# A change to a kernel

A Trainium2 kernel in Tile for eight cores. Each change is traced through the code before it is run; then its result is given, and at the end why.

## The inputs

From the reference program:

~~~python
D_MODEL = 1024
BATCH = 1
SEQ = 1024
DEPTH = 1
MEM_LEN = 256
SB_HEADS = 8
SB_HEAD_DIM = D_MODEL // 16
SB_WIDTH = SB_HEADS * SB_HEAD_DIM
SB_BLOCK = 128
RET_HEADS = 4
RET_QK_DIM = D_MODEL // 8
RET_V_DIM = 2 * RET_QK_DIM
RET_QK_WIDTH = RET_HEADS * RET_QK_DIM
RET_V_WIDTH = RET_HEADS * RET_V_DIM
RET_CHUNK = 128
ROPE_BASE = 10000.0
N_BRANCHES = 2
OFF_SB_Q = 0
OFF_SB_K = OFF_SB_Q + SB_WIDTH
OFF_SB_V = OFF_SB_K + SB_WIDTH
OFF_RET_Q = OFF_SB_V + SB_WIDTH
OFF_RET_K = OFF_RET_Q + RET_QK_WIDTH
OFF_RET_V = OFF_RET_K + RET_QK_WIDTH
OFF_RET_G = OFF_RET_V + RET_V_WIDTH
OFF_GATE = OFF_RET_G + RET_V_WIDTH
IN_WIDTH = OFF_GATE + N_BRANCHES * D_MODEL
MEM_HEADS = 4
MEM_HEAD_DIM = D_MODEL // MEM_HEADS
FFN_HIDDEN = -(-8 * D_MODEL // (3 * 256)) * 256
DN_ALPHA = (2.0 * DEPTH) ** 0.25
DN_BETA = (8.0 * DEPTH) ** -0.25
LN_EPS = 1e-5
kernel_name = "hybrid_stickbreak_retention_deepnorm"
_drawn_inputs = setup_float32
def setup_float32(seed: int = 0) -> dict:
    key = jax.random.key(0)
    ks = jax.random.split(key, 24)
    nrm = lambda k, shape: jax.random.normal(k, shape, jnp.float32)
    def dense(k, fan_in, fan_out, scale=1.0):
        return nrm(k, (DEPTH, fan_in, fan_out)) * (fan_in ** -0.5) * scale
    gain = lambda k: 1.0 + 0.02 * nrm(k, (DEPTH, D_MODEL))
    bias = lambda k, n: 0.02 * nrm(k, (DEPTH, n))
    col_scale = jnp.concatenate([
        jnp.ones((OFF_SB_V,), jnp.float32),
        jnp.full((SB_WIDTH,), DN_BETA, jnp.float32),
        jnp.ones((2 * RET_QK_WIDTH,), jnp.float32),
        jnp.full((RET_V_WIDTH,), DN_BETA, jnp.float32),
        jnp.ones((RET_V_WIDTH + N_BRANCHES * D_MODEL,), jnp.float32)])
    mem_kv_scale = jnp.concatenate([jnp.ones((D_MODEL,), jnp.float32),
                                    jnp.full((D_MODEL,), DN_BETA, jnp.float32)])
    return {
        "x": nrm(ks[0], (BATCH, SEQ, D_MODEL)),
        "mem": nrm(ks[1], (BATCH, MEM_LEN, D_MODEL)),
        "w_in": dense(ks[2], D_MODEL, IN_WIDTH) * col_scale,
        "b_gate": bias(ks[3], N_BRANCHES * D_MODEL),
        "w_sb_o": dense(ks[4], SB_WIDTH, D_MODEL),
        "w_ret_o": dense(ks[5], RET_V_WIDTH, D_MODEL),
        "w_mix_o": dense(ks[6], D_MODEL, D_MODEL, DN_BETA),
        "ln1_g": gain(ks[7]),
        "ln1_b": bias(ks[8], D_MODEL),
        "w_mem_q": dense(ks[9], D_MODEL, D_MODEL),
        "w_mem_kv": dense(ks[10], D_MODEL, 2 * D_MODEL) * mem_kv_scale,
        "w_mem_o": dense(ks[11], D_MODEL, D_MODEL, DN_BETA),
        "ln2_g": gain(ks[12]),
        "ln2_b": bias(ks[13], D_MODEL),
        "w_ffn_in": dense(ks[14], D_MODEL, 2 * FFN_HIDDEN, DN_BETA),
        "w_ffn_out": dense(ks[15], FFN_HIDDEN, D_MODEL, DN_BETA),
        "ln3_g": gain(ks[16]),
        "ln3_b": bias(ks[17], D_MODEL),
    }
def setup_float32(seed=0):
    import zlib
    import numpy as np
    out = dict(_drawn_inputs(seed))
    spreads = {}
    factors = {'b_gate': 38.346,
     'ln1_g': 7.769,
     'ln1_b': 8.092,
     'ln2_g': 7.929,
     'ln2_b': 7.542,
     'ln3_g': 8.162,
     'ln3_b': 8.212}
    for name, (base, spread) in spreads.items():
        noise = np.random.default_rng([zlib.crc32(name.encode()), seed]).standard_normal(out[name].shape)
        drawn = base * np.exp(spread * noise) if base else spread * noise
        out[name] = __import__('jax').numpy.asarray(drawn.astype(out[name].dtype))
    for name, factor in factors.items():
        out[name] = (out[name] * factor).astype(out[name].dtype)
    return out
def setup_inputs():
    return {k: jnp.asarray(v).astype(jnp.bfloat16) for k, v in setup_float32(0).items()}
~~~

## The kernel

This version passes the check below.

~~~python
import math
import ml_dtypes
import numpy as np
import concourse.bass as bass
from concourse import mybir
from concourse.libnrt import PhysicalAddress, get_dma_mask_from_physical, logical_to_physical_core_id
BF = mybir.dt.bfloat16
F32 = mybir.dt.float32
ACT = mybir.ActivationFunctionType
ALU = mybir.AluOpType
AX = mybir.AxisListType
ALPHA = 2.0 ** 0.25
EPS = 1e-5
GROUPS = [list(range(8))]
def input_shard_spec():
    return {}
def _chip(arm):
    base = arm.logical - arm.logical % 8
    return arm.logical % 8, [logical_to_physical_core_id(base + r, arm.node_id_4, trn_type="TRN2") for r in range(8)]
def _engines(src, dsts, per):
    free, got = 0xFFFF, {}
    for d in sorted(dsts, key=lambda d: bin(get_dma_mask_from_physical(src, d)).count("1")):
        ok = [e for e in range(16) if (free & get_dma_mask_from_physical(src, d)) >> e & 1][:per]
        assert len(ok) == per
        got[d] = sum(1 << e for e in ok)
        free &= ~got[d]
    return got
def _send_all(tc, cc, sem, pieces_of):
    for arm in tc.SwitchCoreId([mybir.EngineType.Pool]):
        rank, phys = _chip(arm)
        masks = _engines(phys[rank], phys, 2)
        transfers = []
        for r in range(8):
            pa = PhysicalAddress.from_phys(phys[r])
            transfers.append(bass.RemoteDMATransfer(
                dma_engine_mask=masks[phys[r]],
                pieces=[([a], [bass.Dst(b, rid=pa.rid, pnc=pa.pnc, write_sem=sem.sem)]) for a, b in pieces_of(rank, r)],
            ))
        cc.remote_dma_fused(transfers)
def _send_qk(tc, cc, sem, src, dst):
    for arm in tc.SwitchCoreId([mybir.EngineType.Pool]):
        rank, phys = _chip(arm)
        to = [phys[rank], phys[rank ^ 1]]
        masks = _engines(phys[rank], to, 8)
        cc.remote_dma_fused([bass.RemoteDMATransfer(
            dma_engine_mask=masks[d],
            pieces=[([src], [bass.Dst(dst[:, rank % 2, :], rid=PhysicalAddress.from_phys(d).rid, pnc=PhysicalAddress.from_phys(d).pnc, write_sem=sem.sem)])]) for d in to])
    cc.wait_inc(sem, 16, acquire=[dst[:]])
def _send_pair(tc, cc, sem, pieces):
    for arm in tc.SwitchCoreId([mybir.EngineType.Pool]):
        rank, phys = _chip(arm)
        peer = phys[rank ^ 1]
        pa = PhysicalAddress.from_phys(peer)
        cc.remote_dma_fused([bass.RemoteDMATransfer(
            dma_engine_mask=_engines(phys[rank], [peer], 8)[peer],
            pieces=[([a], [bass.Dst(b, rid=pa.rid, pnc=pa.pnc, write_sem=sem.sem)]) for a, b in pieces])])
    cc.wait_inc(sem, 8, acquire=[b for _, b in pieces])
def _consts():
    bf = ml_dtypes.bfloat16
    i = np.arange(128)
    ident = np.eye(128, dtype=np.float32)
    maskneg = np.where(i[None, :] >= i[:, None], -1e30, 0.0)
    mask01 = (i[None, :] >= i[:, None]).astype(np.float32)
    ones = np.ones((128, 128), np.float32)
    misc = np.concatenate([ident, maskneg, ones / 1024, ones / 256, ], 1).astype(bf)
    half = 64
    inv = (1.0 / (np.float32(10000.0) ** (np.arange(half, dtype=np.float32) / np.float32(half)))).astype(np.float32)
    ang = (np.arange(1024, dtype=np.float32)[:, None] * inv[None, :]).astype(np.float32)
    cos = np.cos(ang).T
    sin = np.sin(ang).T
    rope = np.concatenate([np.concatenate([cos, cos], 0), np.concatenate([sin, -sin], 0)], 1).astype(bf)
    lg = np.log1p(-np.exp2(-5.0 - np.arange(4, dtype=np.float64)))
    pos = np.arange(1024, dtype=np.float64)
    ksc = np.exp(lg[:, None] * (512.0 - pos)[None, :]) * (128.0 ** -0.5)
    ksc = ksc.reshape(4, 8, 128).transpose(0, 2, 1).astype(np.float32)
    isc = np.exp(lg[:, None] * (pos - 512.0)[None, :]).astype(bf)
    dec = np.where(mask01 > 0, np.exp(lg[:, None, None] * (i[None, None, :] - i[None, :, None])), 0.0) * (128.0 ** -0.5)
    return misc, rope, ksc, isc, dec.astype(np.float32)
def kernel(tc, ins, outs):
    nc = tc.nc
    out = outs[0]
    misc_np, rope_np, ksc_np, isc_np, dec_np = _consts()
    misc_d = nc.inline_tensor(misc_np, name="c_misc")
    rope_d = nc.inline_tensor(rope_np, name="c_rope")
    ksc_d = nc.inline_tensor(ksc_np, name="c_ksc")
    isc_d = nc.inline_tensor(isc_np, name="c_isc")
    dec_d = nc.inline_tensor(dec_np, name="c_dec")
    PE, AC = mybir.EngineType.PE, mybir.EngineType.Activation
    x = ins["x"][0]
    mem = ins["mem"][0]
    w_in = ins["w_in"][0]
    kt = lambda w: w.rearrange("(k p) c -> p k c", p=128)
    w_in_k = kt(w_in)
    pid = nc.sync.partition_id()
    head2 = pid // 2
    half = pid % 2
    tl = tc.sbuf_pool(name="tl", bufs=1)
    ra = tc.sbuf_pool(name="ringA", bufs=10)
    pp = tc.psum_pool(name="ps", bufs=1)
    with tl as tl, ra as ringA, pp as psp, tc.manual_schedule(engines={PE, AC, mybir.EngineType.SP, mybir.EngineType.Pool}):
        def ps(shape, dt=F32, tag="g", bufs=4):
            return psp.tile(shape, dt, name="ps", tag=tag, bufs=bufs)
        def slot(ring):
            return ring.tile([128, 8, 512], BF, name="wr", tag="wr")
        def load_cols(ring, w_k, c0, n=512):
            t = slot(ring)
            nc.sync.dma_start(out=t[:, :, 0:n], in_=w_k[:, :, c0:c0 + n])
            return t
        def load_after(ins_, load):
            tc.add_manual_dep(load.ins, ins_.ins.name, mybir.DependencyInfo(mybir.DependencyClass.Sync, mybir.DependencyReason.DATA), reason="an exchange first")
        def copy(e, out, in_):
            return nc.scalar.copy(out, in_) if e == "A" else nc.vector.tensor_copy(out, in_)
        def transpose_rows(dst, src, e):
            p = ps([128, 8, 128], BF, "t", 2)
            for k in range(8):
                nc.tensor.transpose(p[:, k, :], src[:, k * 128:(k + 1) * 128], ident)
            return copy(e, dst, p[:])
        def lin1(w, src, mn=4):
            p = ps([128, 4, 128])
            for m in range(mn):
                for k in range(8):
                    nc.tensor.matmul(p[:, m, :], w[:, k, m * 128:(m + 1) * 128], src[:, k, :], start=k == 0, stop=k == 7)
            return p
        def linT(dst_fn, wch, src, kn=8):
            for hf in range(len(wch)):
                p = ps([128, 4, 128])
                for m in range(4):
                    for k in range(kn):
                        nc.tensor.matmul(p[:, m, :], wch[hf][:, k, m * 128:(m + 1) * 128], src[:, k, :], start=k == 0, stop=k == kn - 1)
                dst_fn(hf, p)
        nc.scalar.preload_act_table_set("sigmoid_and_others")
        sbT = tl.tile([128, 4, 128], BF, name="sbT")
        rtT = tl.tile([128, 8, 128], BF, name="rtT")
        kv = tl.tile([128, 8, 512], BF, name="kv")
        gate = tl.tile([128, 16, 128], BF, name="gate")
        sg = tl.tile([128, 8, 128], BF, name="sg")
        xoT = tl.tile([128, 8, 128], BF, name="xoT")
        vT = tl.tile([128, 2], F32, name="vT")
        nbg = tl.tile([128, 1], F32, name="nbg")
        epsc = tl.tile([128, 1], F32, name="epsc")
        nc.gpsimd.memset(epsc[:], EPS)
        epsa = tl.tile([128, 1], F32, name="epsa")
        nc.gpsimd.memset(epsa[:], EPS / ALPHA ** 2)
        ln3 = tl.tile([128, 2, 1024], BF, name="ln3")
        misc = tl.tile([128, 4, 128], BF, name="misc")
        ident, maskneg, mean1024, mean256 = (misc[:, i, :] for i in range(4))
        send_kv = tl.tile([128, 512], BF, name="send_kv")
        IA = 1.0 / ALPHA
        with tc.sbuf_pool(name="p1", bufs=1) as p1:
            wgc = [p1.tile([128, 8, 128], BF, name="wgc%d" % t) for t in range(3)]
            xT = p1.tile([128, 8, 1024], BF, name="xT")
            wsbqk = p1.tile([128, 8, 2, 64], BF, name="wsbqk")
            wvv = p1.tile([128, 8, 192], BF, name="wvv")
            wrqk = p1.tile([128, 8, 128], BF, name="wrqk")
            krow = p1.tile([128, 8, 128], BF, name="krow")
            idle = krow[:, 0:4, :].rearrange("p a b -> p (a b)")
            nc.vector.memset(idle, 0.0)
            pw = ps([128, 512])
            def warm0(n):
                for _ in range(n):
                    nc.tensor.matmul(pw[:], idle[:, 0:128], idle, start=True, stop=True)
            warm0(13)
            def xT_in(r, n):
                nc.sync.dma_start_transpose(out=xT[:, :, r:r + n], in_=x[r:r + n, :])
            xT_in(0, 256)
            pid_a = nc.scalar.partition_id()
            for t in range(2):
                nc.scalar.dma_start(out=wsbqk[:, :, t, :], in_=w_in_k[:, :, bass.ds(pid_a * 64 + t * 512, 64)])
            nc.scalar.dma_start(out=wvv[:, :, 0:64], in_=w_in_k[:, :, bass.ds(pid_a * 64 + 1024, 64)])
            nc.scalar.dma_start(out=wvv[:, :, 64:192], in_=w_in_k[:, :, bass.ds(pid_a * 128 + 2560, 128)])
            nc.sync.dma_start(out=misc[:], in_=misc_d[:, :].rearrange("p (a b) -> p a b", b=128))
            xT_in(256, 256)
            xT_in(512, 256)
            xT_in(768, 256)
            nc.sync.dma_start(out=wrqk[:], in_=w_in_k[:, :, bass.ds(head2 * 128 + half * 512 + 1536, 128)])
            rope = p1.tile([128, 2, 1024], BF, name="rope")
            nc.sync.dma_start(out=rope[:], in_=rope_d[:, :].rearrange("p (a b) -> p a b", a=2))
            nc.sync.dma_start_transpose(out=xoT[:], in_=x[bass.ds(pid * 128, 128), :])
            mslot = slot(ringA)
            wmkv = mslot[:, 0:4, :].rearrange("p a b -> p (a b)").rearrange("p (k t c) -> p k t c", k=8, t=2)
            memT = mslot[:, 4:8, :].rearrange("p a b -> p (a b)").rearrange("p (k c) -> p k c", k=8)
            nc.sync.dma_start_transpose(out=memT, in_=mem[:, :])
            w_mkv_k = kt(ins["w_mem_kv"][0])
            for t in range(2):
                nc.sync.dma_start(out=wmkv[:, :, t, :], in_=w_mkv_k[:, :, bass.ds(pid * 128 + t * 1024, 128)])
            isc = p1.tile([128, 1024], BF, name="isc")
            nc.sync.dma_start(out=isc[:], in_=isc_d[bass.ds(head2, 1), :].broadcast_to([128, 1024]))
            dec = p1.tile([128, 128], F32, name="dec")
            nc.sync.dma_start(out=dec[:], in_=dec_d[bass.ds(head2, 1), :, :].rearrange("o p c -> (o p) c"))
            ksc = p1.tile([128, 8], F32, name="ksc")
            nc.sync.dma_start(out=ksc[:], in_=ksc_d[bass.ds(head2, 1), :, :].rearrange("o p c -> (o p) c"))
            def load_gc(t):
                return nc.sync.dma_start(out=wgc[t][:], in_=w_in_k[:, :, bass.ds(pid * 128 + 3584 + t * 1024, 128)])
            load_gc(0)
            load_gc(1)
            vecs = tl.tile([2, 128], BF, name="vecs")
            nc.sync.dma_start(out=vecs[0:2, :], in_=ins["b_gate"][0].rearrange("(t a b) -> t a b", t=2, b=128)[:, bass.ds(pid, 1), :].rearrange("t o b -> (t o) b"))
            qT = p1.tile([128, 1024], BF, name="qT")
            kT = p1.tile([128, 1024], BF, name="kT")
            nc.gpsimd.memset(qT[64:128, :], 0.0)
            nc.gpsimd.memset(kT[64:128, :], 0.0)
            vsb = p1.tile([128, 8, 64], BF, name="vsb")
            vrt = p1.tile([128, 8, 128], BF, name="vrt")
            def QK(r, n):
                p = ps([128, 512])
                for k in range(8):
                    nc.tensor.matmul(p[:, 0:n], wsbqk[:, k, :, :], xT[:, k, r:r + n], start=k == 0, stop=k == 7)
                nc.vector.tensor_scalar(qT[0:64, r:r + n], p[0:64, 0:n], 0.125, None, ALU.mult)
                nc.scalar.copy(kT[0:64, r:r + n], p[64:128, 0:n])
            def VV(r):
                p = ps([128, 2, 256])
                for j in range(2):
                    for k in range(8):
                        nc.tensor.matmul(p[:, j, 0:192], xT[:, k, (r + j) * 128:(r + j + 1) * 128], wvv[:, k, :], start=k == 0, stop=k == 7)
                nc.vector.tensor_copy(vsb[:, r:r + 2, :], p[:, :, 0:64])
                nc.scalar.copy(vrt[:, r:r + 2, :], p[:, :, 64:192])
            send_sb = p1.tile([64, 8, 128], BF, name="send_sb")
            send_rt = p1.tile([128, 8, 128], BF, name="send_rt")
            send_g = p1.tile([128, 3, 1024], BF, name="send_g")
            send_qk = p1.tile([128, 1024], BF, name="send_qk")
            W, WT = {}, {}
            def Z(i):
                K = (i + 1) * 128
                beta = p1.tile([128, 1024], BF, name="beta", bufs=3)
                rem = p1.tile([128, 1024], F32, name="rem", bufs=3)
                for c in range(0, K, 512):
                    n = min(512, K - c)
                    last = c + n == K
                    p = ps([128, 512], F32, "z", 2)
                    nc.tensor.matmul(p[:, 0:n], qT[:, i * 128:(i + 1) * 128], kT[:, c:c + n], start=True, stop=not last)
                    if last:
                        nc.tensor.matmul(p[:, n - 128:n], ident, maskneg, start=False, stop=True)
                    nc.scalar.activation(rem[:, c:c + n], p[:, 0:n], ACT.Sigmoid, scale=-1.0)
                    nc.scalar.activation(beta[:, c:c + n], p[:, 0:n], ACT.Sigmoid)
                R = p1.tile([128, 1024], BF, name="R", bufs=3)
                nc.gpsimd.memset(R[:, K - 1:K], 1.0)
                nc.vector.tensor_tensor_scan(R[:, K - 2::-1], rem[:, K - 1:0:-1], rem[:, K - 1:0:-1], 1.0, ALU.mult, ALU.min)
                if i < 4 or i > 5:
                    nc.gpsimd.tensor_tensor(beta[:, 0:K], beta[:, 0:K], R[:, 0:K], ALU.mult)
                else:
                    nc.vector.tensor_tensor(beta[:, 0:K], beta[:, 0:K], R[:, 0:K], ALU.mult)
                W[i] = beta
            def T(i, e):
                p = ps([128, 8, 128], BF, "t", 2)
                for j in range(i + 1):
                    nc.tensor.transpose(p[:, j, :], W[i][:, j * 128:(j + 1) * 128], ident)
                wT = p1.tile([128, 8, 128], BF, name="wT", bufs=2)
                WT[i] = wT
                return copy(e, wT[:, 0:i + 1, :], p[:, 0:i + 1, :])
            def PV(i):
                po = ps([64, 128])
                for j in range(i + 1):
                    nc.tensor.matmul(po[:], vsb[:, j, :], WT[i][:, j, :], start=j == 0, stop=j == i)
                nc.vector.tensor_copy(send_sb[:, i, :], po[:])
            rqk = p1.tile([128, 2, 1024], BF, name="rqk")
            rq, rk = rqk[:, 0, :], rqk[:, 1, :]
            rqs = p1.tile([128, 1024], BF, name="rqs")
            def RP(c):
                sl = slice(c * 512, (c + 1) * 512)
                p = ps([128, 512])
                for k in range(8):
                    nc.tensor.matmul(p[:], wrqk[:, k, :], xT[:, k, sl], start=k == 0, stop=k == 7)
                raw = p1.tile([128, 512], BF, name="rraw", bufs=2)
                nc.scalar.copy(raw[:], p[:])
                ta = p1.tile([128, 512], BF, name="ra", bufs=2)
                tb = p1.tile([128, 512], BF, name="rb", bufs=2)
                nc.vector.tensor_tensor(tb[0:64, :], raw[64:128, :], rope[64:128, 1, sl], ALU.mult)
                nc.vector.tensor_tensor(tb[64:128, :], raw[0:64, :], rope[0:64, 1, sl], ALU.mult)
                nc.vector.tensor_tensor(ta[:], raw[:], rope[:, 0, sl], ALU.mult)
                return nc.vector.tensor_tensor(send_qk[:, sl], ta[:], tb[:], ALU.add)
            def RQS():
                nc.vector.tensor_tensor(rqs[:], rq, isc[:], ALU.mult)
            st = p1.tile([128, 8, 128], BF, name="st")
            state = p1.tile([128, 7, 128], BF, name="state")
            def KR():
                p = ps([128, 8, 128], BF, "t", 2)
                for j in range(7):
                    nc.tensor.transpose(p[:, j, :], rk[:, j * 128:(j + 1) * 128], ident)
                nc.vector.tensor_tensor(krow[:, 0:7, :], p[:, 0:7, :], ksc[:, 0:7].unsqueeze(2).broadcast_to([128, 7, 128]), ALU.mult)
            def SD(h):
                p = ps([128, 4, 128])
                for a in range(4):
                    n = h * 4 + a
                    nc.tensor.matmul(p[:, a, :], rk[:, n * 128:(n + 1) * 128], rq[:, n * 128:(n + 1) * 128], start=True, stop=True)
                nc.vector.tensor_tensor(st[:, h * 4:h * 4 + 4, :], p[:], dec[:].unsqueeze(1).broadcast_to([128, 4, 128]), ALU.mult)
            def SN():
                sums = p1.tile([128, 1024], F32, name="rem", bufs=3)
                sn = sums[:].rearrange("p (n c) -> p n c", c=128)
                for h in range(2):
                    ns = range(4) if h == 0 else range(4, 7)
                    p = ps([128, 4, 128])
                    for n in ns:
                        nc.tensor.matmul(p[:, n % 4, :], krow[:, n, :], vrt[:, n, :], start=True, stop=True)
                    for n in ns:
                        if n:
                            nc.vector.tensor_tensor(sn[:, n, :], p[:, n % 4, :], sn[:, n - 1, :], ALU.add)
                        else:
                            nc.vector.tensor_copy(sn[:, 0, :], p[:, 0, :])
                return sn
            def ST(sn):
                nc.scalar.copy(state[:], sn[:, 0:7, :])
            def RO(h):
                p = ps([128, 4, 128])
                for a in range(4):
                    n = h * 4 + a
                    nc.tensor.matmul(p[:, a, :], vrt[:, n, :], st[:, n, :], start=True, stop=n == 0)
                    if n:
                        nc.tensor.matmul(p[:, a, :], state[:, n - 1, :], rqs[:, n * 128:(n + 1) * 128], start=False, stop=True)
                return copy("AV"[h], send_rt[:, h * 4:h * 4 + 4, :], p[:])
            def MK():
                p = ps([128, 512])
                for k in range(8):
                    nc.tensor.matmul(p[:, 0:256], wmkv[:, k, 0, :], memT[:, k, :], start=k == 0, stop=k == 7)
                for m in range(2):
                    for k in range(8):
                        nc.tensor.matmul(p[:, 256 + m * 128:384 + m * 128], memT[:, k, m * 128:(m + 1) * 128], wmkv[:, k, 1, :], start=k == 0, stop=k == 7)
                return nc.scalar.copy(send_kv[:], p[:])
            def VECS():
                pv = ps([128, 64], BF, "t", 2)
                nc.tensor.transpose(pv[:, 0:2], vecs[:], ident[0:2, 0:2])
                nc.vector.tensor_copy(vT[:], pv[:, 0:2])
                nc.vector.tensor_scalar(nbg[:], pv[:, 1:2], -1.0, None, ALU.mult)
            def rstd_of(dst, var, eps):
                nc.scalar.activation(dst, var, ACT.Ln, bias=eps[:])
                nc.scalar.activation(dst, dst, ACT.Exp, scale=-0.5)
            def residual(src, third=None):
                p = [ps([128, 512], F32, "z", 2) for _ in range(2)]
                if third:
                    p = [(p[0], 0, 512), (p[1], 512, 256), (ps([128, 512], F32, third, {"t": 2, "g": 4}[third]), 768, 256)]
                else:
                    p = [(p[0], 0, 512), (p[1], 512, 512)]
                return p
            def residual_mm(p, src, cs):
                for b, c0, n in (p[c] for c in cs):
                    for m in range(n // 128):
                        nc.tensor.matmul(b[:, m * 128:(m + 1) * 128], src[:, c0 // 128 + m, :], ident, start=m == 0, stop=False, skip_group_check=True)
            def head_norm():
                rt2 = p1.tile([128, 8, 128], BF, name="beta", bufs=3)
                nc.vector.tensor_tensor(rt2[:], rtT[:], rtT[:], ALU.mult)
                pm = ps([128, 4, 128])
                pq = ps([128, 4, 128])
                for src, p in ((rtT, pm), (rt2, pq)):
                    for h in range(4):
                        for e in range(2):
                            nc.tensor.matmul(p[:, h, :], mean256, src[:, 2 * h + e, :], start=e == 0, stop=e == 1)
                var = p1.tile([128, 8, 128], F32, name="rem", bufs=3)
                msq = var[:, 4:8, :]
                rs = p1.tile([128, 8, 128], BF, name="R", bufs=3)
                tn = p1.tile([128, 8, 128], BF, name="R", bufs=3)
                e2 = lambda a: a.rearrange("p (h e) c -> p h e c", e=2)
                bc2 = lambda a: a.unsqueeze(2).broadcast_to([128, 2, 2, 128])
                def half_of(hf):
                    h2, h4 = slice(2 * hf, 2 * hf + 2), slice(4 * hf, 4 * hf + 4)
                    nc.scalar.activation(msq[:, h2, :], pm[:, h2, :], ACT.Square)
                    nc.vector.tensor_tensor(var[:, h2, :], pq[:, h2, :], msq[:, h2, :], ALU.subtract)
                    nc.scalar.activation(var[:, h2, :], var[:, h2, :], ACT.Ln, bias=epsc[:])
                    nc.scalar.activation(rs[:, h2, :], var[:, h2, :], ACT.Exp, scale=-0.5)
                    nc.vector.tensor_tensor(e2(tn[:, h4, :]), e2(rtT[:, h4, :]), bc2(pm[:, h2, :]), ALU.subtract)
                    nc.vector.tensor_tensor(tn[:, h4, :], tn[:, h4, :], sg[:, h4, :], ALU.mult)
                    nc.vector.tensor_tensor(e2(rtT[:, h4, :]), e2(tn[:, h4, :]), bc2(rs[:, h2, :]), ALU.mult)
                return half_of
            def GT(t, cs=(0, 1)):
                for c in cs:
                    sl = slice(c * 512, (c + 1) * 512)
                    p = ps([128, 512])
                    for k in range(8):
                        nc.tensor.matmul(p[:], wgc[t][:, k, :], xT[:, k, sl], start=k == 0, stop=k == 7)
                    if t == 2 and c:
                        e = p1.tile([128, 512], F32, name="sgt")
                        nc.scalar.activation(e[:], p[:], ACT.Exp, bias=nbg[:], scale=-1.0)
                        nc.scalar.activation(e[:], e[:], ACT.Ln, bias=1.0)
                        nc.scalar.activation(send_g[:, t, sl], e[:], ACT.Exp, scale=-1.0)
                    elif t:
                        nc.scalar.activation(send_g[:, t, sl], p[:], ACT.Sigmoid, bias=vT[:, t - 1:t])
                    else:
                        e = p1.tile([128, 512], F32, name="sgt")
                        nc.scalar.activation(e[:], p[:], ACT.Sigmoid)
                        nc.vector.tensor_tensor(send_g[:, t, sl], p[:], e[:], ALU.mult)
            QK(0, 256); warm0(1); Z(0); VV(0); QK(256, 256); Z(1); VV(2); Z(2); Z(3); QK(512, 256); T(0, "V"); QK(768, 256); T(1, "A"); VV(4)
            ca = tc.collective(replica_groups=GROUPS, shared_outs=[rqk[:], kv[:], sbT[:], rtT[:], sg[:], gate[:]], sems=6)
            cc = ca.__enter__()
            token = tl.tile([1, 1], F32, name="token")
            def sent():
                return nc.gpsimd.memset(token[:], 0.0)
            rows = lambda r: slice(r * 128, (r + 1) * 128)
            Z(7); PV(0); T(2, "V"); PV(1); T(3, "A"); RP(0); PV(2); Z(6); RP(1)
            _send_qk(tc, cc, cc.sems[2], send_qk[:], rqk)
            load_after(sent(), load_gc(2))
            wsbo_t = slot(ringA)
            wsbo = wsbo_t[:].rearrange("p (k h) c -> p k (h c)", h=2)
            nc.sync.dma_start(out=wsbo, in_=kt(ins["w_sb_o"][0]))
            PV(3); Z(5); VV(6); MK(); T(7, "A"); Z(4); GT(0, (0,)); KR(); RQS(); GT(0, (1,))
            _send_all(tc, cc, cc.sems[3], lambda rank, r: [(send_g[:, 0, rows(r)], sg[:, rank, :])])
            cc.wait_inc(cc.sems[3], 16, acquire=[sg[:]])
            w_ro, w_mix, w_mq, w_mo = (kt(ins[n][0]) for n in ("w_ret_o", "w_mix_o", "w_mem_q", "w_mem_o"))
            wro = [slot(ringA) for i in range(2)]
            load_after(sent(), nc.sync.dma_start(out=wro[0][:], in_=w_ro[:, :, 0:512]))
            nc.sync.dma_start(out=wro[1][:], in_=w_ro[:, :, 512:1024])
            PV(7); sn = SN(); T(6, "A"); SD(0); VECS(); SD(1); GT(1, (0,)); T(5, "A"); PV(6); ST(sn); T(4, "A"); PV(5); RO(0); PV(4); RO(1)
            _send_all(tc, cc, cc.sems[1], lambda rank, r: [
                (send_rt[:, r, :], rtT[:, rank, :]),
                (send_sb[:, r, :], sbT[(rank % 2) * 64:(rank % 2) * 64 + 64, rank // 2, :])])
            cc.wait_inc(cc.sems[1], 16, acquire=[sbT[:], rtT[:]])
            wmix = [slot(ringA) for i in range(2)]
            load_after(sent(), nc.sync.dma_start(out=wmix[0][:], in_=w_mix[:, :, 0:512]))
            GT(1, (1,)); GT(2, (0,))
            _send_all(tc, cc, cc.sems[4], lambda rank, r: [(send_g[:, 1, rows(r)], gate[:, rank, :])])
            cc.wait_inc(cc.sems[4], 16, acquire=[gate[:, 0:8, :]])
            load_after(sent(), nc.sync.dma_start(out=wmix[1][:], in_=w_mix[:, :, 512:1024]))
            nc.scalar.preload_act_table_set("natural_log_exp_and_others")
            px = residual(xoT, "t")
            residual_mm(px, xoT, range(3))
            half_norm = head_norm()
            half_norm(0)
            GT(2, (1,))
            half_norm(1)
            _send_all(tc, cc, cc.sems[5], lambda rank, r: [(send_g[:, 2, rows(r)], gate[:, 8 + rank, :])])
            cc.wait_inc(cc.sems[5], 16, acquire=[gate[:, 8:16, :]])
            _send_all(tc, cc, cc.sems[0], lambda rank, r: [(send_kv[:], kv[:, rank, :])])
            cc.wait_inc(cc.sems[0], 16, acquire=[kv[:]])
            kv_sent = sent()
            ca.__exit__(None, None, None)
        with tc.sbuf_pool(name="tl2", bufs=1, reuse_waits="tile") as tl2, tc.sbuf_pool(name="ringB", bufs=7, reuse_waits="tile") as ringB:
            def a2(name):
                return tl2.tile([128, 8, 128], BF, name=name, tag="a2", bufs=6)
            def f2(name, shape):
                return tl2.tile(shape, F32, name=name, tag="f2" + str(math.prod(shape) // 65536), bufs=3)
            hT = tl2.tile([128, 2, 11, 128], BF, name="hT")
            def load_gb(i):
                g = tl2.tile([128, 1024], BF, name="gain", bufs=2)
                nc.sync.dma_start(out=g[:], in_=ins["ln%d_g" % i][0].partition_broadcast(128))
                b = tl2.tile([8, 128], BF, name="bias", bufs=2)
                nc.sync.dma_start(out=b[:], in_=ins["ln%d_b" % i][0].rearrange("(a b) -> a b", b=128))
                return g, b
            wmq = [slot(ringA) for i in range(2)]
            gb1 = load_gb(1)
            load_after(kv_sent, nc.sync.dma_start(out=wmq[0][:], in_=w_mq[:, :, 0:512]))
            nc.sync.dma_start(out=wmq[1][:], in_=w_mq[:, :, 512:1024])
            wmo = [load_cols(ringA, w_mo, i * 512) for i in range(2)]
            w_fi_k = kt(ins["w_ffn_in"][0])
            order = [ringB] * 7 + [ringA] * 2
            wfi = []
            def load_fi(g):
                n = 256 if g < 5 else 128
                t = slot(order[g])
                wfi.append(t)
                return [nc.sync.dma_start(out=t[:, :, a * n:(a + 1) * n], in_=w_fi_k[:, :, bass.ds(half * 1408 + a * 2816 + g * 256, n)]) for a in range(2)][0]
            gb2 = load_gb(2)
            for g in range(4):
                load_fi(g)
            mi = a2("mi")
            y_sb = tl2.tile([128, 8, 128], F32, name="ysb", tag="f4", bufs=1)
            def sb_out(hf, p):
                ss = slice(hf * 4, hf * 4 + 4)
                if hf == 0:
                    nc.vector.scalar_tensor_tensor(y_sb[:, ss, :], p[:], IA, gate[:, ss, :], ALU.mult, ALU.mult)
                    return
                nc.scalar.activation(y_sb[:, ss, :], p[:], ACT.Copy, scale=IA)
                nc.gpsimd.tensor_tensor(y_sb[:, ss, :], y_sb[:, ss, :], gate[:, ss, :], ALU.mult)
            linT(sb_out, [wsbo[:, :, 0:512], wsbo[:, :, 512:1024]], sbT, kn=4)
            def ret_out(hf, p):
                t = f2("rot", [128, 4, 128])
                for q in range(2):
                    s = slice(q * 2, q * 2 + 2)
                    ss = slice(hf * 4 + q * 2, hf * 4 + q * 2 + 2)
                    nc.vector.scalar_tensor_tensor(t[:, s, :], p[:, s, :], IA, gate[:, 8 + ss.start:8 + ss.stop, :], ALU.mult, ALU.mult)
                    nc.vector.tensor_tensor(mi[:, ss, :], y_sb[:, ss, :], t[:, s, :], ALU.add)
            def warm(n):
                p = ps([128, 512])
                for _ in range(n):
                    nc.tensor.matmul(p[:], ident, misc[:, 0:4, :], start=True, stop=True)
            def rows_mm(p, wch, src, ks, cs=None, last=False):
                for k in ks:
                    for c in cs or range(len(p)):
                        b, c0, n = p[c]
                        nc.tensor.matmul(b[:, 0:n], src[:, k, :], wch[c0 // 512][:, k, c0 % 512:c0 % 512 + n], start=False, stop=last and k == ks[-1], skip_group_check=True)
            def ln_stats(p, st6):
                mv = tl2.tile([128, 2], F32, name="mv")
                nc.vector.bn_aggr(mv[:], st6[:])
                rs = tl2.tile([128, 1], F32, name="rs3")
                rstd_of(rs[:], mv[:, 1:2], epsa)
                return mv, rs
            def rows_ln(dst, p, wch, src, ks, gb):
                st6 = tl2.tile([128, len(p), nc.vector.BN_STATS_DIM], F32, name="st6_%d" % len(p))
                yg = a2("yg")
                yr = yg[:].rearrange("p a b -> p (a b)")
                gain, bias = gb
                for c, (b, c0, n) in enumerate(p):
                    rows_mm(p, wch, src, ks, (c,), True)
                    nc.vector.bn_stats(st6[:, c, :], b[:, 0:n])
                    cs = slice(c0, c0 + n)
                    nc.scalar.copy(yr[:, cs], b[:, 0:n])
                    nc.gpsimd.tensor_tensor(yr[:, cs], yr[:, cs], gain[:, cs], ALU.mult)
                t = [ps([128, 2, 128], F32, *a) for a in (("g", 4), ("z", 2), ("t", 2), ("z", 2))]
                ch = lambda a, k: a[:, k * 128:(k + 1) * 128]
                TORD = (0, 2, 1, 3)
                for q in TORD:
                    for m in range(2):
                        nc.tensor.matmul(t[q][:, m, :], bias[:], ident[0:8, 2 * q + m:2 * q + m + 1].broadcast_to([8, 128]), start=m == 0, stop=False, skip_group_check=True)
                mv, rs = ln_stats(p, st6)
                ds = tl2.tile([128, 128], BF, name="ds")
                im = tl2.tile([128, 128], BF, name="im")
                dm = tl2.tile([128, 128], BF, name="dm")
                nc.vector.tensor_scalar(im[:], ident, mv[:, 0:1], -1.0, ALU.mult, ALU.mult)
                nc.vector.tensor_scalar(ds[:], ident, rs[:, 0:1], None, ALU.mult)
                nc.scalar.activation(dm[:], im[:], ACT.Copy, scale=rs[:, 0:1])
                for q in TORD:
                    for m in range(2):
                        nc.tensor.matmul(t[q][:, m, :], yg[:, 2 * q + m, :], ds[:], start=False, stop=False, skip_group_check=True)
                    for m in range(2):
                        nc.tensor.matmul(t[q][:, m, :], ch(gain, 2 * q + m), dm[:], start=False, stop=True, skip_group_check=True)
                    copy("VVAA"[q], dst[:, 2 * q:2 * q + 2, :], t[q][:])
            KORD = (0, 1, 4, 5, 2, 3, 6, 7)
            def cols_mm(banks, per, w_of, src, after, order=KORD):
                M = len(banks) * per
                for k in order[:4]:
                    for m in range(M):
                        nc.tensor.matmul(banks[m // per][:, m % per, :], w_of(m, k), src[:, k, :], start=k == 0 and m % per == 0, stop=False, skip_group_check=True)
                for m in range(M):
                    for k in order[4:]:
                        nc.tensor.matmul(banks[m // per][:, m % per, :], w_of(m, k), src[:, k, :], start=False, stop=k == order[-1], skip_group_check=True)
                    after(m)
            pr = [ps([128, 4, 128]) for _ in range(2)]
            cols_mm(pr, 4, lambda m, k: wro[m // 4][:, k, (m % 4) * 128:(m % 4 + 1) * 128], rtT, lambda m: ret_out(m // 4, pr[m // 4]) if m % 4 == 3 else None)
            x1T = a2("x1T")
            rows_ln(x1T, px, wmix, mi, range(8), gb1)
            mq = a2("mq")
            P = a2("P")[:].rearrange("p (a b) c -> p a (b c)", b=2)
            pT = a2("pT")[:].rearrange("p (a b) c -> p a b c", b=2)
            oT = a2("oT")
            mx = tl2.tile([128, 4], F32, name="mx")
            nmx = tl2.tile([128, 4], F32, name="nmx")
            sm = tl2.tile([128, 4], F32, name="sm")
            rc = tl2.tile([128, 4], F32, name="rc")
            def scores(h):
                p = ps([128, 256])
                for d in range(2):
                    nc.tensor.matmul(p[:], mq[:, 2 * h + d, :], kv[:, 2 * h + d, 0:256], start=d == 0, stop=d == 1)
                hs = slice(h, h + 1)
                nc.vector.reduce_max(mx[:, hs], p[:], AX.X)
                nc.vector.tensor_scalar(nmx[:, hs], mx[:, hs], -0.0625, None, ALU.mult)
                pe = f2("pe", [128, 256])
                nc.scalar.activation(pe[:], p[:], ACT.Exp, bias=nmx[:, hs], scale=0.0625, accum_out=sm[:, hs])
                nc.vector.reciprocal(rc[:, hs], sm[:, hs])
                nc.vector.tensor_scalar(P[:, h, :], pe[:], rc[:, hs], None, ALU.mult)
            def probs_t(h):
                p = ps([128, 2, 128], BF, "t", 2)
                for m in range(2):
                    nc.tensor.transpose(p[:, m, :], P[:, h, m * 128:(m + 1) * 128], ident)
                copy("VVAA"[h], pT[:, h, :, :], p[:])
            def mem_o(h):
                p = ps([128, 2, 128])
                for e in range(2):
                    for m in range(2):
                        nc.tensor.matmul(p[:, e, :], kv[:, 2 * h + e, 256 + m * 128:384 + m * 128], pT[:, h, m, :], start=m == 0, stop=m == 1)
                if h % 2:
                    nc.scalar.activation(oT[:, 2 * h:2 * h + 2, :], p[:], ACT.Copy, scale=IA)
                else:
                    nc.vector.tensor_scalar(oT[:, 2 * h:2 * h + 2, :], p[:], IA, None, ALU.mult)
            mqp = [ps([128, 2, 128]) for _ in range(4)]
            def mq_out(m):
                if m % 2:
                    copy("AV"[m // 2 % 2], mq[:, m - 1:m + 1, :], mqp[m // 2][:])
                if m in (3, 5):
                    scores((m - 3) // 2)
            cols_mm(mqp, 2, lambda m, k: wmq[m // 4][:, k, (m % 4) * 128:(m % 4 + 1) * 128], x1T, mq_out)
            px = residual(x1T, "g")
            scores(2)
            residual_mm(px, x1T, (0,))
            scores(3)
            probs_t(0)
            residual_mm(px, x1T, (1, 2))
            probs_t(1)
            mem_o(0)
            probs_t(2)
            mem_o(1)
            probs_t(3)
            rows_mm(px, wmo, oT, (0, 1))
            mem_o(2)
            rows_mm(px, wmo, oT, (2,))
            mem_o(3)
            rows_mm(px, wmo, oT, (3, 4))
            x2T = a2("x2T")
            rows_ln(x2T, px, wmo, oT, (5, 6, 7), gb2)
            xpT = a2("xpT")
            got = [tl2.tile([128, 512], BF, name="got%d" % c) for c in range(2)]
            evs = [slot(ringA) for _ in range(2)]
            ev = [evs[c // 2][:].rearrange("p a b -> p (a b)")[:, (c % 2) * 2048:(c % 2 + 1) * 2048].rearrange("p (r f) -> p r f", r=8) for c in range(4)]
            cx = tc.collective(replica_groups=GROUPS, shared_outs=[xpT[:], got[0][:], got[1][:], evs[0][:], evs[1][:]], sems=7)
            cc = cx.__enter__()
            _send_pair(tc, cc, cc.sems[0], [(x2T[:], xpT[:])])
            load_after(sent(), load_fi(4))
            load_fi(5)
            wfo = []
            for g in range(3):
                n = 4 if g < 2 else 3
                t = slot(order[6 + g])
                tv = t[:].rearrange("p (a h) c -> p a (h c)", h=2)
                nc.sync.dma_start(out=tv[:, 0:n, :], in_=ins["w_ffn_out"][0][bass.ds(half * 1408 + g * 512, n * 128), :].rearrange("(k p) c -> p k c", p=128))
                wfo.append(tv)
            nc.sync.dma_start(out=ln3[:, 0, :], in_=ins["ln3_g"][0].partition_broadcast(128))
            nc.sync.dma_start(out=ln3[:, 1, :], in_=ins["ln3_b"][0].partition_broadcast(128))
            def ffn_act(o, g, p, n=2):
                t = tl2.tile([128, 2, 128], F32, name="fsi", bufs=2)
                nc.scalar.activation(t[:, 0:n, :], p[:, 0:n, :], ACT.Silu)
                nc.vector.scalar_tensor_tensor(hT[:, o, 2 * g:2 * g + n, :], t[:, 0:n, :], IA, p[:, n:2 * n, :], ALU.mult, ALU.mult)
            nc.scalar.preload_act_table_set("silu_and_others")
            for o, src in ((0, x2T), (1, xpT)):
                pf = [ps([128, 4, 128]) for _ in range(2)]
                cols_mm(pf, 4, lambda m, k: wfi[m // 4][:, k, (m % 4) * 128:(m % 4 + 1) * 128], src, lambda m: ffn_act(o, m // 4, pf[m // 4]) if m % 4 == 3 else None)
                for g in range(2, 6):
                    ffn_act(o, g, lin1(wfi[g], src, 4 if g < 5 else 2), 2 if g < 5 else 1)
            nc.scalar.preload_act_table_set("natural_log_exp_and_others")
            py = residual(x2T, "t")
            residual_mm(py, x2T, range(3))
            pp_ = [ps([128, 512]) for _ in range(2)]
            part = [tl2.tile([128, 512], BF, name="part%d" % c) for c in range(2)]
            def ffn_out(o, p, ks, first, last):
                b, c0, n = p
                for k in ks:
                    nc.tensor.matmul(b[:, 0:n], hT[:, o, k, :], wfo[k // 4][:, k % 4, c0:c0 + n], start=first and k == 0, stop=last and k == ks[-1], skip_group_check=True)
            for c in range(2):
                ffn_out(1, (pp_[c], c * 512, 512), range(11), True, True)
                cs = slice(c * 512, (c + 1) * 512)
                copy("VA"[c], part[c][:], pp_[c][:])
                _send_pair(tc, cc, cc.sems[1 + c], [(part[c][:], got[c][:])])
            st6 = tl2.tile([128, 4, nc.vector.BN_STATS_DIM], F32, name="st6q")
            Q = [slice(q * 256, q * 256 + 256) for q in range(4)]
            pq_ = lambda q: py[0][0][:, Q[q]] if q < 2 else py[q - 1][0][:, 0:256]
            ffn_out(0, py[0], range(11), False, False)
            for q in (2, 3):
                ffn_out(0, py[q - 1], range(4), False, False)
            nc.tensor.matmul(py[0][0][:], ident, got[0][:], start=False, stop=True, skip_group_check=True)
            for q in range(2):
                nc.vector.bn_stats(st6[:, q, :], pq_(q))
            for q in (2, 3):
                nc.tensor.matmul(pq_(q), ident, got[1][:, Q[q - 2]], start=False, stop=False, skip_group_check=True)
                ffn_out(0, py[q - 1], range(4, 11), False, True)
                nc.vector.bn_stats(st6[:, q, :], pq_(q))
            mv, rs3 = ln_stats(py, st6)
            yo = a2("yo")[:].rearrange("p a b -> p (a b)")
            nmr = tl2.tile([128, 1], F32, name="nmr")
            yz = tl2.tile([128, 256], F32, name="yz")
            nc.vector.scalar_tensor_tensor(yz[:], pq_(0), mv[:, 0:1], ln3[:, 0, Q[0]], ALU.subtract, ALU.mult)
            nc.vector.scalar_tensor_tensor(nmr[:], mv[:, 0:1], -1.0, rs3[:], ALU.mult, ALU.mult)
            nc.vector.scalar_tensor_tensor(yo[:, Q[0]], yz[:], rs3[:, 0:1], ln3[:, 1, Q[0]], ALU.mult, ALU.add)
            for q in (1, 2, 3):
                yn = tl2.tile([128, 256], BF, name="yn", bufs=2)
                nc.scalar.activation(yn[:], pq_(q), ACT.Identity, scale=rs3[:, 0:1], bias=nmr[:, 0:1])
                nc.vector.tensor_tensor(yn[:], yn[:], ln3[:, 0, Q[q]], ALU.mult)
                nc.vector.tensor_tensor(yo[:, Q[q]], yn[:], ln3[:, 1, Q[q]], ALU.add)
            for arm in tc.SwitchCoreId([mybir.EngineType.Pool]):
                rank, phys = _chip(arm)
                if rank == 0:
                    n = sum(bin(get_dma_mask_from_physical(phys[r], phys[0])).count("1") for r in range(1, 8))
                    for c in range(4):
                        cc.wait_inc(cc.sems[3 + c], n, acquire=[ev[c]])
                else:
                    pa = PhysicalAddress.from_phys(phys[0])
                    for c in range(4):
                        cc.remote_dma_fused([bass.RemoteDMATransfer(
                            dma_engine_mask=get_dma_mask_from_physical(phys[rank], phys[0]),
                            pieces=[([yo[:, Q[c]]], [bass.Dst(ev[c][:, rank, :], rid=pa.rid, pnc=pa.pnc, write_sem=cc.sems[3 + c].sem)])])])
            cx.__exit__(None, None, None)
            with tc.If(pid == 0):
                own = lambda c: nc.sync.dma_start(out=out[0, 0:128, Q[c]], in_=yo[:, Q[c]])
                for c in range(3):
                    own(c)
                for c in range(4):
                    nc.sync.dma_start(out=out[0].rearrange("(r p) f -> p r f", p=128)[:, 1:8, Q[c]], in_=ev[c][:, 1:8, :])
                    if c == 0:
                        own(3)
~~~

## The check

Each version is built for the chip and then run in the instruction-level simulator with its race detector on. The run must end, and the outputs must be finite and agree with the reference within bounds. A version can fail by a data race, a semaphore race, a deadlock, NaN or inf, wrong values, a read of memory that it has not written, or a refusal by the build. The simulator fills memory that was never written with NaN and refuses most reads of bytes that still belong to an earlier tile. Tile gives a tile its slot at its first write; tiles of one tag take their slots in the order in which the code first writes them, while other ready work may be reordered; a deadlock over slots is found when the kernel is built. The race detector takes semaphore waits and drains, with what follows from them, as order. Queue order serves between TensorE's matmuls and transposes, except in the row-tile case below; on another engine it does not order a compute instruction's write after an earlier compute instruction's read, whatever the distance. It also counts as data races, when nothing orders them, two engines on one PSUM bank and 32-partition quadrant, reads included; two matmuls from different row tiles of one tiling mode into one bank and quadrant; and two Pool instructions in which different Q7 cores both read or both write the same 16 partitions, the cores being counted from each operand's start partition. A wait on an engine's compute instruction covers its earlier compute instructions. Most reads of SBUF or PSUM bytes last written under another tensor's name are refused, padding included.

## Change 1, to the kernel above

~~~diff
--- before.py
+++ after.py
@@ -480,20 +480,25 @@
                 rs = tl2.tile([128, 1], F32, name="rs3")
                 rstd_of(rs[:], mv[:, 1:2], epsa)
                 return mv, rs
-            def rows_ln(dst, p, wch, src, ks, gb):
+            def rows_ln(dst, p, wch, src, ks0, ks, gb):
                 st6 = tl2.tile([128, len(p), nc.vector.BN_STATS_DIM], F32, name="st6_%d" % len(p))
                 yg = a2("yg")
                 yr = yg[:].rearrange("p a b -> p (a b)")
                 gain, bias = gb
+                def scaled(c):
+                    b, c0, n = p[c]
+                    nc.vector.tensor_tensor(yr[:, c0:c0 + n], b[:, 0:n], gain[:, c0:c0 + n], ALU.mult)
                 for c, (b, c0, n) in enumerate(p):
-                    rows_mm(p, wch, src, ks, (c,), True)
+                    rows_mm(p, wch, src, ks if c else ks0, (c,), True)
                     nc.vector.bn_stats(st6[:, c, :], b[:, 0:n])
-                    cs = slice(c0, c0 + n)
-                    nc.scalar.copy(yr[:, cs], b[:, 0:n])
-                    nc.gpsimd.tensor_tensor(yr[:, cs], yr[:, cs], gain[:, cs], ALU.mult)
-                t = [ps([128, 2, 128], F32, *a) for a in (("g", 4), ("z", 2), ("t", 2), ("z", 2))]
+                    if c == 0:
+                        nc.scalar.copy(yr[:, 0:n], b[:, 0:n])
+                        nc.gpsimd.tensor_tensor(yr[:, 0:n], yr[:, 0:n], gain[:, 0:n], ALU.mult)
+                    if c == 1:
+                        scaled(c)
+                t = [ps([128, 2, 128], F32, *a) for a in (("t", 2), ("z", 2), ("g", 4), ("z", 2))]
                 ch = lambda a, k: a[:, k * 128:(k + 1) * 128]
-                TORD = (0, 2, 1, 3)
+                TORD = (2, 0, 3, 1)
                 for q in TORD:
                     for m in range(2):
                         nc.tensor.matmul(t[q][:, m, :], bias[:], ident[0:8, 2 * q + m:2 * q + m + 1].broadcast_to([8, 128]), start=m == 0, stop=False, skip_group_check=True)
@@ -502,6 +507,7 @@
                 im = tl2.tile([128, 128], BF, name="im")
                 dm = tl2.tile([128, 128], BF, name="dm")
                 nc.vector.tensor_scalar(im[:], ident, mv[:, 0:1], -1.0, ALU.mult, ALU.mult)
+                scaled(2)
                 nc.vector.tensor_scalar(ds[:], ident, rs[:, 0:1], None, ALU.mult)
                 nc.scalar.activation(dm[:], im[:], ACT.Copy, scale=rs[:, 0:1])
                 for q in TORD:
@@ -510,7 +516,7 @@
                     for m in range(2):
                         nc.tensor.matmul(t[q][:, m, :], ch(gain, 2 * q + m), dm[:], start=False, stop=True, skip_group_check=True)
                     copy("VVAA"[q], dst[:, 2 * q:2 * q + 2, :], t[q][:])
-            KORD = (0, 1, 4, 5, 2, 3, 6, 7)
+            KORD = (4, 5, 0, 1, 6, 7, 2, 3)
             def cols_mm(banks, per, w_of, src, after, order=KORD):
                 M = len(banks) * per
                 for k in order[:4]:
@@ -523,7 +529,7 @@
             pr = [ps([128, 4, 128]) for _ in range(2)]
             cols_mm(pr, 4, lambda m, k: wro[m // 4][:, k, (m % 4) * 128:(m % 4 + 1) * 128], rtT, lambda m: ret_out(m // 4, pr[m // 4]) if m % 4 == 3 else None)
             x1T = a2("x1T")
-            rows_ln(x1T, px, wmix, mi, range(8), gb1)
+            rows_ln(x1T, px, wmix, mi, range(8), range(8), gb1)
             mq = a2("mq")
             P = a2("P")[:].rearrange("p (a b) c -> p a (b c)", b=2)
             pT = a2("pT")[:].rearrange("p (a b) c -> p a b c", b=2)
@@ -579,9 +585,9 @@
             mem_o(2)
             rows_mm(px, wmo, oT, (2,))
             mem_o(3)
-            rows_mm(px, wmo, oT, (3, 4))
+            rows_mm(px, wmo, oT, (3, 4, 5), (0,))
             x2T = a2("x2T")
-            rows_ln(x2T, px, wmo, oT, (5, 6, 7), gb2)
+            rows_ln(x2T, px, wmo, oT, (6, 7), range(3, 8), gb2)
             xpT = a2("xpT")
             got = [tl2.tile([128, 512], BF, name="got%d" % c) for c in range(2)]
             evs = [slot(ringA) for _ in range(2)]
~~~

### Trace

1. The diff, in order.
 - `rows_ln` gains a `ks0` argument. Piece 0 uses `ks0` and pieces 1 and 2 use `ks`. It touches the banks of `px`.
 - The evacuation into `yr` changes. Piece 0 keeps ScalarE then Pool. Pieces 1 and 2 become one VectorE multiply from PSUM by `gain`.
 - The four `t` tiles exchange tags ("t", "z", "g", "z"), and `TORD` becomes (2, 0, 3, 1).
 - `scaled(2)` is placed after the write of `im`.
 - `KORD` becomes (4, 5, 0, 1, 6, 7, 2, 3). It is the default order of `cols_mm`.
 - The first call of `rows_ln` passes `range(8), range(8)`. The second passes `(6, 7), range(3, 8)`, after a `rows_mm` of `(3, 4, 5)` on piece 0 only.

2. The contraction counts of the second `rows_ln`.
 - Before it, `rows_mm(px, wmo, oT, (0, 1))` and `(2,)` cover all three pieces.
 - Piece 0 then gets 3, 4, 5 through `cs=(0,)`, which is truthy, and 6, 7 inside `rows_ln`. That makes 0 to 7 once each.
 - Pieces 1 and 2 get 0, 1, 2 and then 3 to 7, again once each.
 - `last and k == ks[-1]` falls on k = 7 in every piece. Every matmul has `start=False` on top of `residual_mm`, whose m = 0 started each bank.
 - `oT[:, 6:8]` is written by `mem_o(3)` before any reader of k = 6. The counts agree.

3. `scaled(c)` operands.
 - `b[:, 0:n]` is fp32 in PSUM, and `gain` and `yr` are bf16 in SBUF. There is one PSUM input on VectorE, and the output lies in SBUF.
 - The PSUM page of the Trainium skill allows at most one tensor input from PSUM, so this is legal.
 - For c = 1 in both calls the columns are 512:768. For c = 2 they are 768:1024. Piece 0 covers 0:512. All 1024 columns of `yr` are written under `yg`.

4. Is any chunk of `yg` read before it is written?
 - q = 2 reads chunks 4 and 5, columns 512:768, written by `scaled(1)`.
 - q = 0 reads chunks 0 and 1, written by ScalarE then Pool.
 - q = 3 reads chunks 6 and 7, columns 768:1024, written by `scaled(2)`.
 - `scaled(2)` stands in the code ahead of the loop with the `yg` matmuls, so each read has a tracked earlier writer. Nothing is missing here.

5. Do the new tags starve each other?
 - In the first call `px` holds both "z" slots and one "t" slot. First writes follow TORD: t[2] in "g", t[0] in "t", t[3] in "z", t[1] in "z".
 - t[0] takes the "t" slot that `px[2]` does not hold, so it need not wait for `scaled(2)`.
 - t[3] and t[1] take the "z" slots of pieces 0 and 1. The last readers of those are `bn_stats`, the ScalarE copy and `scaled(1)`, all traced earlier and waiting on no `t` matmul.
 - In the second call `px[2]` sits in "g". The `mem_o` tiles have left the other "g" slots, so t[2] finds one, and both "t" slots are past `probs_t`.
 - `scaled(2)` waits only on piece 2's matmuls. No cycle forms.

6. Bank conflicts. `bn_stats` and `scaled` are both VectorE. For piece 0, VectorE and ScalarE read one bank as before, and Tile's tracker serialises two engines within a tensor. The four `t` matmul groups start at m = 0 of their own banks with the bias. Closed.

7. The new `KORD` inside `cols_mm`. The start flag there is unchanged:
 `start=k == 0 and m % per == 0`
 - Is k = 0 still the first contraction step issued? `order[:4]` is now (4, 5, 0, 1), so it is the third.
 - Take `pr`, per = 4, M = 8, bank 0.
 - k = 4, m = 0..3: `start=False`. Each 128-column region adds where bits are set and overwrites where they are clear.
 - k = 5, m = 0..3: `start=False`, so each adds to the k = 4 product.
 - k = 0, m = 0: `start=True`. By the Trainium skill's page "PSUM — Partial Sum Buffer", this clears the bits of the whole 2 KiB bank over the quadrants written, then overwrites its own elements. Columns 0:128 now hold only the k = 0 product.
 - k = 0, m = 1, 2, 3: `start=False`, but the bits are clear, so each overwrites. The k = 4 and k = 5 products of those regions are gone too.
 - k = 1, then 6, 7, 2, 3: these add. The last has `stop=k == order[-1]`, k = 3.
 - The result is the sum over k in {0, 1, 2, 3, 6, 7}. Two of eight contraction chunks are missing from every output.

8. Does another matmul restore them? The second loop covers only `order[4:]` = (6, 7, 2, 3). No call passes its own `order`, so the default serves `pr`, `mqp` and both passes of `pf`. For `mqp` per = 2: k = 0, m = 0 clears the bank and m = 1 overwrites, with the same loss. For `pf` it is the same with per = 4. `skip_group_check=True` turns off the group check on these matmuls.

9. Size of the loss. `ret_out` gets the retention output projection without chunks 4 and 5 of `rtT`, the two halves of head 2. A quarter of the contraction is missing from one mixing branch. The memory query loses a quarter of x1, and eight of the eleven hidden chunks per half in the FFN come from products lacking a quarter of x2. The final LayerNorm does not hide this.

10. Could the earlier k = 4 matmul fail otherwise?
 - It writes "g" banks whose bits earlier matmuls of other tiles left set, so it may add onto an earlier tile's sum. If the simulator counts that accumulation as a read, it could be refused.
 - Otherwise the stale sums vanish at k = 0, since every region of the bank is then overwritten. No stale or NaN content reaches a reader, and what is read is finite.

11. Ranking. Steps 2 to 6 find the `rows_ln` rewrite sound. The `KORD` change is certain on every schedule: the bank clear comes at the third contraction step and discards chunks 4 and 5. The forecast is finite but wrong outputs. The lesser possibility is a refusal of the accumulation onto an earlier tile's bytes.

Verdict before the run: it gives wrong values (chance of passing: 3 in 100).

### Result

The version read memory that it had not written, or went out of bounds.

~~~text
concourse.bass_interp.WorkerFailure: Worker process crashed during simulation: 1 (exit code 1), 2 (exit code 1), 3 (exit code 1), 4 (exit code 1), 5 (exit code 1), 6 (exit code 1), 7 (exit code 1), 8 (exit code 1)
Worker 1 raised RuntimeError: Attempt to read data for psum tensor ps_3947 (id: 62) accessed memory that's potentially conflicting with
- ps_2796 (line 102, id: 58)
(The other workers' errors are in this exception's `raised`, and on stderr.)
~~~

## Trying a fix

Steps 7 and 10 found this: with `order[:4]` = (4, 5, 0, 1), `start=k == 0` no longer marks the first contraction step, so a k = 4 matmul accumulates on bytes of an earlier tile. The message shows it: line 102 is likely the matmul or tile line, `ps_2796` the slot's earlier tile, `ps_3947` the new one. The start must fall on `order[0]`.

~~~diff
--- before.py
+++ after.py
@@ -522,5 +522,5 @@
                 for k in order[:4]:
                     for m in range(M):
-                        nc.tensor.matmul(banks[m // per][:, m % per, :], w_of(m, k), src[:, k, :], start=k == 0 and m % per == 0, stop=False, skip_group_check=True)
+                        nc.tensor.matmul(banks[m // per][:, m % per, :], w_of(m, k), src[:, k, :], start=k == order[0] and m % per == 0, stop=False, skip_group_check=True)
                 for m in range(M):
                     for k in order[4:]:
~~~

The first matmul into each bank, k = 4 with m % per = 0, now clears the bank's bits; the other regions overwrite at k = 4, and all eight chunks then add. That holds for `pr`, `mqp` and `pf`. No tile, count or slot changes. What remains is a fault in the `rows_ln` rewrite that the first stop hid; steps 2 to 6 hold against that. Chance of passing: 90 in 100.

The patched version passed the check.

The run confirms the start-flag repair, with the whole `rows_ln` rewrite in place; the patched version was not run on a chip. It cures the fault, adds no order and gives up no part of the change. No run tested the `rows_ln` hunks alone. Line 102, "likely the matmul or tile line", is the line `return psp.tile(shape, dt, name="ps", tag=tag, bufs=bufs)`, and the message gives it with `ps_2796`.

## Why change 1 failed

By the Trainium skill's page "PSUM — Partial Sum Buffer", a matmul without `first_mm` adds where the written bit is set, and a `first_mm` matmul clears the bits. The old `KORD` began with 0, so the clear came first in each bank.

A chip would be harmed (not run). By that page it raises no error here: k = 4 and 5 are lost at k = 0, leaving six of eight contraction chunks.

The trace in hindsight. Steps 7 and 8 found the faulty line, and step 7's arithmetic for a chip holds. The forecast failed in step 11. Step 10 rightly left open that "If the simulator counts that accumulation as a read, it could be refused"; step 11 ranked this as "the lesser possibility".

The check's own text points to it: the simulator "refuses most reads of bytes that still belong to an earlier tile". An add must read the old sum. The refusal comes at k = 4, before k = 0 and before any output is compared, so it is met first.

Step 9 also miscounts. `cols_mm` on `pf` covers `wfi[0]` and `wfi[1]`. `ffn_act` writes `hT[:, o, 2 * g:2 * g + n, :]` with g = 0 and 1, so four of the eleven hidden chunks are affected, not eight. Groups 2 to 5 go through `lin1`, whose order starts at 0.

The pass of the patched version agrees with the finding of steps 2 to 6 that the `rows_ln` rewrite is sound.

To carry over. When a change reorders a contraction loop, check that the start flag follows the first step issued and not a fixed index. A `start=False` matmul onto set bits, over bytes that an earlier tile wrote last, reads that tile's bytes, so under this simulator it is a refused read before it is a wrong value.
